# A change to a kernel

A Trainium2 kernel in Tile. Each change is traced through the code before it is run; then its result is given, and at the end why.

## The inputs

From the reference program:

~~~python
D_MODEL = 1024
BATCH = 1
SEQ = 1024
DEPTH = 2
N_MIXERS = 2
RWKV_HEAD = 64
RWKV_HEADS = D_MODEL // RWKV_HEAD
DECAY_LORA = 64
AAA_LORA = 64
MV_LORA = 32
GATE_LORA = 160
GN_EPS = 64e-5
N_RWKV_BRANCHES = 6
ATT_HEADS = 16
QK_HEAD = 64
V_HEAD = 64
Q_LORA = 256
KV_LORA = 128
IDX_HEADS = 8
IDX_DIM = 64
TOPK_MAX = 256
Q_BLOCK = 128
DSA_IN = Q_LORA + KV_LORA + IDX_DIM + IDX_HEADS
REL_BUCKETS = 32
REL_MAX_DIST = 128
D_FF = 2816
CONV_W = 3
DN_ALPHA = (2 * DEPTH) ** 0.25
DN_BETA = (8 * DEPTH) ** -0.25
LN_EPS = 1e-5
kernel_name = "hybrid_rwkv7_dsa_convffn_deepnorm"
~~~

The reference program's inputs, by name, type and shape:

~~~text
x: float32 [1, 1024, 1024]
ln_g: float32 [2, 2, 1024]
ln_b: float32 [2, 2, 1024]
rwkv_mix: float32 [1, 6, 1024]
rwkv_w_rkv: float32 [1, 3, 1024, 1024]
rwkv_w0: float32 [1, 1024]
rwkv_w1: float32 [1, 1024, 64]
rwkv_w2: float32 [1, 64, 1024]
rwkv_a0: float32 [1, 1024]
rwkv_a1: float32 [1, 1024, 64]
rwkv_a2: float32 [1, 64, 1024]
rwkv_v0: float32 [0, 1024]
rwkv_v1: float32 [0, 1024, 32]
rwkv_v2: float32 [0, 32, 1024]
rwkv_g1: float32 [1, 1024, 160]
rwkv_g2: float32 [1, 160, 1024]
rwkv_k_k: float32 [1, 1024]
rwkv_k_a: float32 [1, 1024]
rwkv_r_k: float32 [1, 16, 64]
rwkv_lnx_g: float32 [1, 1024]
rwkv_lnx_b: float32 [1, 1024]
rwkv_w_o: float32 [1, 1024, 1024]
dsa_w_in: float32 [1, 1024, 456]
dsa_q_norm_g: float32 [1, 256]
dsa_kv_norm_g: float32 [1, 128]
dsa_w_uq: float32 [1, 256, 1024]
dsa_w_uk: float32 [1, 16, 64, 128]
dsa_w_uv: float32 [1, 16, 128, 64]
dsa_w_qidx: float32 [1, 256, 512]
dsa_kidx_g: float32 [1, 64]
dsa_kidx_b: float32 [1, 64]
dsa_w_o: float32 [1, 1024, 1024]
rel_bias: float32 [32, 16]
ffn_w_up: float32 [2, 1024, 5632]
ffn_conv_w: float32 [2, 3, 5632]
ffn_conv_b: float32 [2, 5632]
ffn_w_down: float32 [2, 2816, 1024]
~~~

## The kernel

This version passes the check below. Parts that the changes do not touch are left out, as marked.

~~~python
import math
from contextlib import ExitStack, nullcontext
import concourse.bass as bass
import concourse.tile as tile
from concourse import mybir
F32 = mybir.dt.float32
F32R = mybir.dt.float32r
BF16 = mybir.dt.bfloat16
AF = mybir.ActivationFunctionType
ALU = mybir.AluOpType
AX = mybir.AxisListType
D = 1024
T = 1024
KT = 8
E05 = math.exp(-0.5)
ALPHA = 4.0 ** 0.25
LN_EPS = 1e-5
GN_EPS = 64e-5
F_FF = 2816
NF = F_FF // 128
V_MIX, V_W0, V_A0, V_KK, V_KA, V_RK = 0, 48, 56, 64, 72, 80
V_CW, V_CB = 88, 88 + 2 * 3 * 44
V_END = V_CB + 2 * 44
B_LG, B_LB, B_LN = 0, 1, 2
class Ctx:
    pass
def f32(ap):
    return ap.bitcast(F32)
def split(k, raw, hi, lo, hi_eng="a", lo_eng="p"):
    nc = k.nc
    if hi_eng == "a":
        nc.scalar.copy(hi, raw)
    elif hi_eng == "v":
        nc.vector.tensor_copy(hi, raw)
    else:
        nc.gpsimd.tensor_scalar(hi, raw, 1.0, 0.0, ALU.mult, ALU.add)
    eng = nc.vector if lo_eng == "v" else nc.gpsimd
    eng.tensor_tensor(lo, raw, f32(hi), ALU.subtract)
def mm3(k, ps, lhs, rhs, start, stop):
    mm = k.nc.tensor.matmul
    mm(ps, lhs[0], rhs[0], start=start, stop=False)
    mm(ps, lhs[0], rhs[1], start=False, stop=False)
    mm(ps, lhs[1], rhs[0], start=False, stop=stop)
def rstd_of(k, pool, var, n, eps, scale=1.0, tag="rs"):
    nc = k.nc
    ve = pool.tile([128, n], F32, name="ve", tag=tag + "v", bufs=2)
    nc.vector.tensor_scalar(ve, var, scale, eps, ALU.mult, ALU.add)
    rs = pool.tile([128, n], F32, name="rs", tag=tag + "r", bufs=2)
    nc.gpsimd.tensor_tensor(rs, ve, k.mhalf[:, :n], ALU.pow)
    return rs
def layer_norm_rows(k, pool, res, g, b, out):
    nc = k.nc
    st = pool.tile([128, 2, 6], F32, name="st", tag="lnst", bufs=4)
    for h in range(2):
        nc.vector.bn_stats(st[:, h, :], res[h])
    mv = pool.tile([128, 2], F32, name="mv", tag="lnmv", bufs=4)
    nc.vector.bn_aggr(mv, st.rearrange("p a b -> p (a b)"))
    rs = rstd_of(k, pool, mv[:, 1:2], 1, LN_EPS, tag="ln")
    nm = pool.tile([128, 1], F32, name="nm", tag="lnnm", bufs=4)
# ... lines 60 to 64 left out
def load_rows(k, pool, idx, tag, bufs):
    t = pool.tile([128, D], F32, name=f"row{idx}", tag=tag, bufs=bufs)
    k.nc.sync.dma_start(t, k.bvec[idx : idx + 1, :].to_broadcast([128, D]))
    return t
def wsplit(k, u, ap, n=512, lo_eng="v", raw=None):
    raw = (raw or u)("wr")[:, :n]
    lo, hi = u("wl", F32R)[:, :n], u("wh", F32R)[:, :n]
    k.nc.sync.dma_start(raw, ap)
    split(k, raw, hi, lo, "a", lo_eng)
    return hi, lo
def out_z(k, acc, Z, z, g):
    zt = [z(tt, g) for tt in range(4)]
    for i in range(4):
        pt = acc("zt")
        for tt in range(4):
            k.nc.tensor.transpose(pt[:, tt * 128 : (tt + 1) * 128], zt[tt][:, i * 128 : (i + 1) * 128], k.ident)
        split(k, pt, Z[:, 0, i], Z[:, 1, i], "a", "v")
    return Z
def out_proj(k, pool, u, raw, acc, res_tile, Z, w_ap, src, dst, hf, ln_row, row_tag, row_bufs):
    nc = k.nc
    res = {}
    for ch in range(2):
        a = [acc("wo") for _ in range(4)]
        for kt in range(KT):
# ... lines 89 to 93 left out
        for tt in range(4):
# ... lines 95 to 102 left out
    for tt in range(4):
# ... lines 104 to 108 left out
def rwkv(k, src, dst):
    nc, tc = k.nc, k.tc
    with ExitStack() as es:
        P_ = es.enter_context(tc.tile_pool(name="rw", bufs=1))
        PS = es.enter_context(tc.tile_pool(name="rwps", bufs=1, space=bass.MemoryType.PSUM))
        DR = es.enter_context(tc.tile_pool(name="rwdr", bufs=1, space=bass.MemoryType.DRAM))
        zs = DR.tile([T, D], F32, name="zs")
        gsc = DR.tile([2, 160, 512], F32, name="gsc")
        def u(name, dt=F32):
            return P_.tile([128, 512], dt, name=name, tag="u", bufs=k.NU)
        def t(name, dt=F32):
            return P_.tile([128, 512], dt, name=name, tag="t", bufs=5)
        def w4(name, shape):
            return P_.tile(shape, F32, name=name, tag="w", bufs=1)
        def acc(name):
            return PS.tile([128, 512], F32, name=name, tag="acc", bufs=4)
        def mi(name):
            return PS.tile([128, 512], F32, name=name, tag="mi", bufs=1)
        def ud(name):
            return PS.tile([128, 512], F32, name=name, tag="ud", bufs=1)
        def stp(name):
            return PS.tile([128, 512], F32, name=name, tag="st", bufs=2)
        maskA = P_.tile([128, 128], F32, name="maskA")
        nc.sync.dma_start(maskA, k.c_maskA)
        selB = P_.tile([40, 4, 128], F32R, name="selB")
# ... lines 134 to 136 left out
        bsel = P_.tile([128, 2], F32, name="bsel")
        nc.sync.dma_start(bsel, k.c_bsel)
        smask = P_.tile([128, 512], F32, name="smask")
        nc.vector.memset(smask, 1.0)
        nc.vector.memset(smask.rearrange("p (c i) -> p c i", i=64)[:, :, 0:1], 0.0)
        omka = P_.tile([128, 8], F32, name="omka")
        nc.vector.tensor_scalar(omka, k.vec[:, V_KA : V_KA + 8], -1.0, 1.0, ALU.mult, ALU.add)
        omm = P_.tile([128, 48], F32, name="omm")
        nc.vector.tensor_scalar(omm, k.vec[:, V_MIX : V_MIX + 48], -1.0, 1.0, ALU.mult, ALU.add)
        SB = [P_.tile([128, 4, 2, 64], F32, name=f"S{g}") for g in range(2)]
        for z in SB:
            nc.gpsimd.memset(z, 0.0)
        halo = P_.tile([128, 8], F32, name="halo")
# ... lines 150 to 152 left out
        def load_x(hf):
            xT = P_.tile([128, 8, 513], F32, name="xT", tag="xT", bufs=1)
# ... lines 155 to 172 left out
        def mixed(hf, kt, n, xx=None):
            xT = st[hf]["xT"]
            xm, lo, hi = t("xm"), u("xml", F32R), u("xmh", F32R)
            c = V_MIX + 8 * n + kt
            mix = k.vec[:, c : c + 1]
            if xx is not None:
                nc.vector.scalar_tensor_tensor(xm, xx, mix, xT[:, kt, 1:513], ALU.mult, ALU.add)
            else:
                nc.scalar.activation(xm, xT[:, kt, 1:513], AF.Copy, scale=omm[:, c - V_MIX : c - V_MIX + 1])
                nc.vector.scalar_tensor_tensor(xm, xT[:, kt, 0:512], mix, xm, ALU.mult, ALU.add)
            split(k, xm, hi, lo, "a", "p")
            return hi, lo
        def wtile(ap, n=512, lo_eng="v"):
            return wsplit(k, u, ap, n, lo_eng, raw)
        def raw(name):
            return P_.tile([128, 512], F32, name=name, tag="raw", bufs=3)
        def lora1(hf):
# ... lines 190 to 200 left out
            hw = P_.tile([128, 512], F32R, name="hw", tag="hw", bufs=1)
# ... lines 202 to 205 left out
            ha = P_.tile([128, 512], F32R, name="ha", tag="ha", bufs=1)
# ... lines 207 to 229 left out
        def vproj(hf, g):
            a = proj(hf, 2, g, True)
            v = un[hf, g]["v"] = []
            for tt in range(4):
                v.append(P_.tile([128, 512], F32, name="v", tag="v", bufs=4))
                nc.scalar.copy(v[tt], a[tt])
        def slot(ap, x):
            return ap.rearrange("p (c x i) -> p c x i", x=2, i=64)[:, :, x, :]
        def v2(ap):
            return ap.rearrange("p (c i) -> p c i", i=64)
        def lora2(hf, g):
            h_ = st[hf]
            AR = P_.tile([128, 4, 1024], F32, name="AR", tag="AR", bufs=2)
# ... lines 243 to 254 left out
        def decays(hf, g):
            s = un[hf, g]
            AR, sg = s["AR"], s["sg"]
            BK = P_.tile([128, 4, 1024], F32, name="BK", tag="BK", bufs=1)
            PC = P_.tile([128, 4, 8], F32, name="PC", tag="PC", bufs=2)
# ... lines 260 to 277 left out
        def head_sums(ps, src_, i):
            for tt in range(4):
                nc.tensor.matmul(
                    ps[:, tt, 2 * i : 2 * i + 2], src_[:, tt * 128 : (tt + 1) * 128], bsel, start=True, stop=True
                )
        def kproj(hf, g):
            s = un[hf, g]
            AR, BK = s["AR"], s["BK"]
# ... lines 286 to 299 left out
            rn = P_.tile([128, 4, 8], F32, name="rn", tag="rn", bufs=1)
# ... lines 301 to 305 left out
            rnb = P_.tile([40, 512], F32R, name="rnb", tag="rnb", bufs=1)
# ... lines 307 to 313 left out
        def bonus(hf, g):
            s = un[hf, g]
            AR, BK = s["AR"], s["BK"]
            bon = P_.tile([128, 4, 8], F32, name="bon", tag="bon", bufs=2)
# ... lines 318 to 329 left out
        def rproj(hf, g):
            AR = un[hf, g]["AR"]
            a = proj(hf, 0, g, False)
            for i in range(4):
                nc.scalar.copy(slot(AR[:, i], 1), v2(a[i]))
        def prep(hf, g):
            s = un[hf, g]
            AR, BK = s["AR"], s["BK"]
            s["MA"], s["B"] = [], []
            for c in range(8):
                cs = slice(128 * c, 128 * c + 128)
                if c % 4 == 0:
                    MA = P_.tile([128, 4, 8, 128], F32, name="MA", tag="MA", bufs=2)
# ... lines 343 to 353 left out
                B = P_.tile([128, 4, 128], F32, name="B", tag="B", bufs=8)
# ... lines 355 to 359 left out
        def invert(hf, g):
            s = un[hf, g]
            Ln = [m.rearrange("p c a i -> p (c a) i") for m in s["MA"]]
            Lt = P_.tile([128, 32, 32], F32, name="Lt", tag="Lt", bufs=1)
# ... lines 364 to 369 left out
            tmp = P_.tile([128, 256], F32, name="ltmp")
# ... lines 371 to 381 left out
            for sub in range(2):
                L = Ln[sub]
                TX = w4("TX", [128, 32, 32])
# ... lines 385 to 403 left out
        def uv_fill(hf, g, c):
            s = un[hf, g]
            if c == 0:
                s["UV"] = []
                s["lgb"] = [P_.tile([128, 512], F32, name=n, tag=n, bufs=1) for n in ("lg", "lb")]
# ... lines 409 to 413 left out
            UV = P_.tile([128, 8, 64], F32, name="UV", tag="UV", bufs=2)
# ... lines 415 to 422 left out
        def wkv(hf, g, c):
            s = un[hf, g]
            MA, B, AR = s["MA"][c // 4][:, c % 4], s["B"][c], s["AR"]
            q, tt = c % 2, c // 2
            if q == 0:
                s["y"] = P_.tile([128, 512], F32, name="y", tag="y", bufs=2)
            S = SB[g]
            UV = s["UV"].pop(0) if c else uv_fill(hf, g, 0)
# ... lines 431 to 441 left out
            U0 = P_.tile([128, 8, 64], F32, name="U0", tag="U0", bufs=1)
            nc.scalar.copy(U0[64:], sp[:64])
            ups = PS.tile([128, 8, 64], F32, name="ups", tag="ud", bufs=1)
# ... lines 445 to 447 left out
            dps = PS.tile([128, 4, 64], F32, name="dps", tag="ud", bufs=1)
# ... lines 449 to 470 left out
        def gnorm(hf, g, tt):
# ... lines 472 to 474 left out
            mu = P_.tile([128, 8], F32, name="mu", tag="gnm", bufs=3)
# ... lines 476 to 478 left out
            sq = P_.tile([128, 512], F32, name="ysq", tag="tg", bufs=1)
            nc.scalar.activation(sq, y, AF.Square)
            vs = P_.tile([128, 8], F32, name="vs", tag="gvs", bufs=3)
            nc.vector.tensor_reduce(vs, sq.rearrange("p (a v) -> p a v", v=64), AX.X, ALU.add)
            s["gn"] = y, rstd_of(k, P_, vs, 8, GN_EPS, 1.0 / 64, tag="gn")
        def gnorm_out(hf, g, tt, after):
            s = un[hf, g]
            y, rs = s["gn"]
            y3 = y.rearrange("p (a v) -> p a v", v=64)
            z = s["v"][tt]
            with tc.issue_after(after.ins) if after is not None else nullcontext():
                nc.vector.tensor_tensor(y3, y3, rs[:, :, None].to_broadcast([128, 8, 64]), ALU.mult)
                nc.gpsimd.tensor_tensor(y, y, s["lgb"][0], ALU.mult)
                nc.gpsimd.tensor_tensor(z, z, y, ALU.add)
            row = (hf * 4 + tt) * 128
            nc.sync.dma_start(zs[row : row + 128, 512 * g : 512 * g + 512], z)
        def post(hf):
# ... lines 496 to 500 left out
            for j in range(4):
                nc.sync.dma_start(gr[32 * j : 32 * j + 32], gsc[hf, 128:160])
            nc.scalar.copy(gs, gr)
            nc.vector.tensor_tensor(gs[32:64], gr[32:64], f32(gs[32:64]), ALU.subtract)
            nc.vector.tensor_tensor(gs[96:], gr[96:], f32(gs[96:]), ALU.subtract)
            g2 = {}
            def z(tt, g):
                if g not in g2:
                    g2h, g2l = wtile(k.w_g2[:, g * 512 : (g + 1) * 512])
                    g2r, g2s = raw("g2r"), u("g2s", F32R)
                    nc.sync.dma_start(g2r, k.w_g2s[:, g * 512 : (g + 1) * 512])
                    nc.scalar.copy(g2s, g2r)
                    nc.vector.tensor_tensor(g2s[64:], g2r[64:], f32(g2s[64:]), ALU.subtract)
                    g2[g] = g2h, g2l, g2s
                g2h, g2l, g2s = g2[g]
                zt = u("zt")
                row = (hf * 4 + tt) * 128
                tsl = slice(tt * 128, tt * 128 + 128)
                nc.sync.dma_start(zt, zs[row : row + 128, g * 512 : (g + 1) * 512])
                gp = acc("gp")
                mm3(k, gp, (gh[:, tsl], gl[:, tsl]), (g2h, g2l), True, False)
                nc.tensor.matmul(gp, gs[:, tsl], g2s, start=False, stop=True)
                nc.vector.tensor_tensor(zt, zt, gp, ALU.mult)
                return zt
            def prep_z(g, tag, bufs):
                return out_z(k, acc, P_.tile([128, 2, 4, 512], F32R, name="Z", tag=tag, bufs=bufs), z, g)
            def finish(Z):
                out_proj(
                    k, P_, u, raw, acc, lambda: [u("res"), u("res")], Z, k.w_wo, src, dst, hf, B_LN, ("w", "Lt"), 1
                )
            return prep_z, finish
        units = [(hf, g) for hf in range(2) for g in range(2)]
        order = "x0 l0 r0 d0 k0 v0 b0 a0 x1 l1 r1 i0 d1 w0".split()
        def stage(n, i):
            if not 0 <= i < 4:
# ... lines 536 to 541 left out
            elif n == "w":
                for c in range(8):
                    wkv(*un_, c)
            else:
                {"l": lora2, "r": rproj, "d": decays, "k": kproj, "v": vproj, "b": bonus, "a": prep, "i": invert}[n](*un_)
        done = set()
        for j in range(-1, 5):
            for o in order:
                n, i = o[0], j + int(o[1:])
                if (n, i) not in done and i >= 0:
                    done.add((n, i))
                    stage(n, i)
        z0, finish0 = post(0)
# ... lines 555 to 557 left out
        finish0(Z0)
        Z1.append(z1(1, "BK", 1))
        finish1(Z1)
def load_xT(k, pool, src, xh, xl, tmp, psum, keep=None):
    nc = k.nc
    for tt in range(8):
        xr = tmp(f"xr{tt}")
        nc.sync.dma_start(xr, src[tt * 128 : (tt + 1) * 128, :])
        for g in range(2):
            pt = psum("pt")
            for i in range(4):
                kt = 4 * g + i
                nc.tensor.transpose(pt[:, i * 128 : (i + 1) * 128], xr[:, kt * 128 : (kt + 1) * 128], k.ident)
            pv = pt[:, :512].rearrange("p (a b) -> p a b", a=4)
            sl = (slice(None), slice(4 * g, 4 * g + 4), slice(128 * tt, 128 * tt + 128))
            nc.scalar.copy(xh[sl], pv)
            nc.vector.tensor_tensor(xl[sl], pv, f32(xh[sl]), ALU.subtract)
        if keep is not None:
            keep(tt, xr)
def ffn(k, layer, src, dst):
    nc, tc = k.nc, k.tc
    G = 2
    with ExitStack() as es:
        P_ = es.enter_context(tc.tile_pool(name=f"ff{layer}", bufs=1))
        PS = es.enter_context(tc.tile_pool(name=f"ffps{layer}", bufs=1, space=bass.MemoryType.PSUM))
        def w4(name, tag, bufs, dt=F32):
            return P_.tile([128, 1024], dt, name=name, tag=tag, bufs=bufs)
        xh = P_.tile([128, 8, 1024], F32R, name="xh")
        xl = P_.tile([128, 8, 1024], F32R, name="xl")
        acc = {}
        def keep(tt, xr):
            for ch in range(2):
                acc[tt, ch] = P_.tile([128, 512], F32, name=f"acc{tt}_{ch}")
                nc.vector.tensor_scalar(acc[tt, ch], xr[:, ch * 512 : (ch + 1) * 512], ALPHA, None, ALU.mult)
        load_xT(
            k, P_, src, xh, xl, lambda n: w4(n, "tmp", 4),
            lambda n: PS.tile([128, 512], F32, name=n, tag="dd", bufs=4), keep,
        )
        def up(f):
            wr = w4("wr", "wr", 3)
            nc.sync.dma_start(
                wr.rearrange("p (a b) -> p a b", a=8),
                k.w_up[layer].rearrange("(a p) c -> p a c", p=128)[:, :, f * 128 : (f + 1) * 128],
            )
            wh, wl = w4("wuh", "wu", 4, F32R), w4("wul", "wu", 4, F32R)
            split(k, wr, wh, wl, "a", "p")
            ps = PS.tile([128, 1024], F32, name="ups", tag="uu", bufs=2)
            for hf in range(2):
                ts = slice(512 * hf, 512 * hf + 512)
                for kt in range(KT):
                    cs = slice(128 * kt, 128 * kt + 128)
                    mm3(k, ps[:, ts], (wh[:, cs], wl[:, cs]), (xh[:, kt, ts], xl[:, kt, ts]), kt == 0, kt == KT - 1)
            o = w4("cv", "tmp", 4)
# ... lines 611 to 622 left out
        for f in range(NF):
            wd = w4("wd", "wr", 3)
            nc.sync.dma_start(wd, k.w_down[layer, f * 128 : (f + 1) * 128, :])
            gate = up(f)
            val = up(NF + f)
            nc.scalar.activation(gate, gate, AF.Silu)
            nc.vector.tensor_tensor(val, val, gate, ALU.mult)
            hh, hl = w4("hh", "h", 6, F32R), w4("hl", "h", 6, F32R)
            split(k, val, hh, hl, "a", "v")
            wdh, wdl = w4("wdh", "wd", 6, F32R), w4("wdl", "wd", 6, F32R)
            split(k, wd, wdh, wdl, "a", "p")
            hs.append((hh, hl, wdh, wdl))
            if len(hs) == G:
                for tt in range(8):
                    tsl = slice(128 * tt, 128 * tt + 128)
                    for ch in range(2):
                        cs = slice(512 * ch, 512 * ch + 512)
                        ps = PS.tile([128, 512], F32, name="dd", tag="dd", bufs=4)
                        for i, (a, b, c, d) in enumerate(hs):
                            mm3(k, ps, (a[:, tsl], b[:, tsl]), (c[:, cs], d[:, cs]), i == 0, i == G - 1)
                        nc.vector.tensor_tensor(acc[tt, ch], acc[tt, ch], ps, ALU.add)
                hs = []
        lng = load_rows(k, P_, B_LN + 4 * layer + 2, "tmp", 4)
        lnb = load_rows(k, P_, B_LN + 4 * layer + 3, "tmp", 4)
        for tt in range(8):
            r = [acc[tt, 0], acc[tt, 1]]
            layer_norm_rows(k, P_, r, lng, lnb, r)
            for ch in range(2):
                nc.sync.dma_start(dst[tt * 128 : (tt + 1) * 128, ch * 512 : (ch + 1) * 512], r[ch])
def dsa(k, src, dst):
    nc, tc = k.nc, k.tc
    TOPK = 256
    NEG = -1e30
    with ExitStack() as es:
        P_ = es.enter_context(tc.tile_pool(name="ds", bufs=1))
        PS = es.enter_context(tc.tile_pool(name="dsps", bufs=1, space=bass.MemoryType.PSUM))
        DR = es.enter_context(tc.tile_pool(name="dsdr", bufs=1, space=bass.MemoryType.DRAM))
        zs = DR.tile([T, D], F32, name="zs")
        def u(name, dt=F32):
            return P_.tile([128, 512], dt, name=name, tag="u", bufs=6)
        def tagged(tag, bufs, cols=512):
            return lambda name, dt=F32: P_.tile([128, cols], dt, name=name, tag=tag, bufs=bufs)
        qr, qw, qs_, cm_, ph_, ol_ = tagged("qr", 2), tagged("qw", 4), tagged("qs", 2), tagged("cm", 3, 256), tagged("ph", 3), tagged("ols", 1)
        def w4(name, shape=(128, 1024), dt=F32):
            return P_.tile(list(shape), dt, name=name, tag="tmp", bufs=8)
        def acc(name):
            return PS.tile([128, 512], F32, name=name, tag="l", bufs=4)
        def big(name, shape):
            return P_.tile(list(shape), F32R, name=name, tag="big", bufs=3)
        def small(name, n, dt=F32, bufs=4):
            return P_.tile([128, n], dt, name=name, tag=name, bufs=bufs)
        XTh = P_.tile([128, 4, 1024], F32R, name="XTh")
        XTl = P_.tile([128, 4, 1024], F32R, name="XTl")
        kv = P_.tile([128, 8, 128], F32, name="kv")
        widx = P_.tile([128, 8, 8], F32, name="widx")
        rows = {}
        def x_load(tt):
            rows[tt] = []
            for g in range(2):
                xr = u("xr")
                nc.sync.dma_start(xr, src[tt * 128 : tt * 128 + 128, 512 * g : 512 * g + 512])
                rows[tt].append(xr)
        x_load(0)
        win = []
        for kt in range(KT):
            if kt in (2, 5):
                x_load(kt // 2)
            wt = w4("win", (128, 2, 512), F32R)
            raw = qr("wr")
            nc.sync.dma_start(raw[:, :456], k.w_in[kt * 128 : (kt + 1) * 128, :])
            split(k, raw[:, :456], wt[:, 0, :456], wt[:, 1, :456], "a", "pv"[kt % 2])
            win.append(wt)
        grow = tagged("ph", 3)("grow")
        nc.sync.dma_start(grow, k.dsa_rows[0:1, :].to_broadcast([128, 512]))
        xt, hts = {}, {}
        def x_T(tt):
            if tt % 2 == 0:
                xt[tt // 2] = big("X", (128, 2, 8, 256))
            X = xt[tt // 2]
            for g in range(2):
                pt = acc("pt")
                for i in range(4):
                    nc.tensor.transpose(
                        pt[:, i * 128 : (i + 1) * 128], rows[tt][g][:, i * 128 : (i + 1) * 128], k.ident
                    )
                pv = pt.rearrange("p (a b) -> p a b", a=4)
                sl = (slice(4 * g, 4 * g + 4), slice(128 * (tt % 2), 128 * (tt % 2) + 128))
                nc.scalar.copy(X[:, 0, sl[0], sl[1]], pv)
                nc.vector.tensor_tensor(X[:, 1, sl[0], sl[1]], pv, f32(X[:, 0, sl[0], sl[1]]), ALU.subtract)
        def w_in(t8):
            X = xt[t8 // 2]
            ps = acc("win")
            tsl = slice(128 * (t8 % 2), 128 * (t8 % 2) + 128)
            for kt in range(KT):
                mm3(
                    k, ps[:, :456], (X[:, 0, kt, tsl], X[:, 1, kt, tsl]), (win[kt][:, 0, :456], win[kt][:, 1, :456]),
                    kt == 0, kt == KT - 1,
                )
            va = small("va", 3)
            junk = u("junk")
            nc.scalar.activation(junk[:, :256], ps[:, :256], AF.Square, scale=1.0 / 16, accum_out=va[:, 0:1])
            nc.scalar.activation(
                junk[:, 256:384], ps[:, 256:384], AF.Square, scale=128.0 ** -0.5, accum_out=va[:, 1:2]
            )
            st = small("st", 6)
            nc.vector.bn_stats(st, ps[:, 384:448])
            mv = small("mv", 2)
            nc.vector.bn_aggr(mv, st)
            nc.vector.tensor_scalar(va[:, 0:2], va[:, 0:2], 1e-6, None, ALU.add)
            nc.vector.tensor_scalar(va[:, 2:3], mv[:, 1:2], LN_EPS, None, ALU.add)
            rs = small("rs3", 3)
            nc.gpsimd.tensor_tensor(rs, va, k.mhalf[:, :3], ALU.pow)
            hn = hts[t8] = u("hn")
            nc.vector.scalar_tensor_tensor(hn[:, :256], ps[:, :256], rs[:, 0:1], grow[:, :256], ALU.mult, ALU.mult)
            nc.vector.scalar_tensor_tensor(
                hn[:, 256:384], ps[:, 256:384], rs[:, 1:2], grow[:, 256:384], ALU.mult, ALU.mult
            )
            nc.vector.tensor_scalar(hn[:, 384:448], ps[:, 384:448], mv[:, 0:1], rs[:, 2:3], ALU.subtract, ALU.mult)
            nc.vector.tensor_scalar(widx[:, t8, :], ps[:, 448:456], 8.0 ** -0.5 * 0.125, None, ALU.mult)
            nc.vector.tensor_tensor(hn[:, 384:448], hn[:, 384:448], grow[:, 384:448], ALU.mult)
            nc.vector.tensor_tensor(hn[:, 384:448], hn[:, 384:448], grow[:, 448:512], ALU.add)
            nc.vector.tensor_copy(hn[:, 448:512], hn[:, 384:448])
            return nc.gpsimd.tensor_scalar(kv[:, t8], hn[:, 256:384], 1.0, 0.0, ALU.mult, ALU.add)
        def h_T(t8):
            pt = acc("ht")
            for i in range(4):
                nc.tensor.transpose(pt[:, i * 128 : (i + 1) * 128], hts[t8][:, i * 128 : (i + 1) * 128], k.ident)
            pv = pt.rearrange("p (a b) -> p a b", a=4)
            ksl = slice(128 * t8, 128 * t8 + 128)
            nc.scalar.copy(XTh[:, :, ksl], pv)
            nc.vector.tensor_tensor(XTl[:, :, ksl], pv, f32(XTh[:, :, ksl]), ALU.subtract)
        def w_in_steps(t0):
            for tt in range(t0, t0 + 4):
                if tt + 2 < 8 and tt + 2 not in rows:
                    x_load(tt + 2)
                x_T(tt)
                if tt > t0:
                    last_[0] = w_in(tt - 1)
                if tt > t0 + 1:
                    h_T(tt - 2)
                yield
            w_in(t0 + 3)
            h_T(t0 + 2)
            yield
            h_T(t0 + 3)
        last_ = [None]
        for _ in w_in_steps(0):
            pass
        last = last_[0]
        toep = P_.tile([128, 16, 256], F32, name="toep")
        nc.sync.dma_start(toep, k.toep)
        c31 = P_.tile([128, 16], F32, name="c31")
        nc.sync.dma_start(c31, k.c31[0:1, :].to_broadcast([128, 16]))
        for h in range(0, 16, 2):
            with tc.issue_after(last.ins):
                nc.gpsimd.tensor_tensor(
                    toep[:, h : h + 2], toep[:, h : h + 2], c31[:, h : h + 2, None].to_broadcast([128, 2, 256]),
                    ALU.subtract,
                )
        wuv = P_.tile([128, 16, 64], F32, name="wuv")
        nc.sync.dma_start(wuv, k.w_uv)
        cmask = P_.tile([128, 256], F32, name="cmask")
        nc.gpsimd.memset(cmask, 0.0)
        nc.gpsimd.affine_select(
            cmask[:, 128:], cmask[:, 128:], pattern=[[-1, 128]], compare_op=ALU.is_ge, fill=NEG, base=0,
            channel_multiplier=1,
        )
        wq = []
        for kt in range(2):
            wq.append(wsplit(k, qw, k.w_qidx[kt * 128 : (kt + 1) * 128, :], raw=qr))
        QS = {}
        def qidx(lo, n):
            QS[lo] = big("QS", (128, 8, n))
            for m in range(4):
                cs = slice(128 * m, 128 * m + 128)
                ps = acc("qi")
                for kt in range(2):
                    mm3(
                        k, ps[:, :n], (wq[kt][0][:, cs], wq[kt][1][:, cs]),
                        (XTh[:, kt, lo : lo + n], XTl[:, kt, lo : lo + n]), kt == 0, kt == 1,
                    )
                for j in range(2):
                    q_, pj = QS[lo][:, 2 * m + j], ps[64 * j : 64 * j + 64, :n]
                    nc.scalar.copy(q_[:64], pj)
                    if j:
                        nc.scalar.copy(q_[64:], pj)
                        nc.vector.tensor_tensor(q_[64:], pj, f32(q_[64:]), ALU.subtract)
                    else:
                        nc.vector.tensor_tensor(q_[64:], pj, f32(q_[:64]), ALU.subtract)
        sc = {}
        def indexer(b):
            W = 128 * (b + 1)
            s = P_.tile([128, W], F32, name=f"sc{b}")
            sc[b] = s
            lo = 256 if b < 4 else 512
            qs = slice(128 * b - lo, 128 * b - lo + 128)
            for n0 in range(0, W, 512):
                n1 = min(W, n0 + 512)
                n = n1 - n0
                for h in range(8):
                    ps = acc("si")
                    q_ = QS[lo][:, h, qs]
                    nc.tensor.matmul(ps[:, :n], q_, XTh[:, 3, n0:n1], start=True, stop=False)
                    nc.tensor.matmul(ps[:, :n], q_, XTl[:, 3, n0:n1], start=False, stop=True)
                    r = u("relu")
                    nc.scalar.activation(r[:, :n], ps[:, :n], AF.Relu)
                    if h == 0:
                        nc.vector.tensor_scalar(s[:, n0:n1], r[:, :n], widx[:, b, 0:1], None, ALU.mult)
                    else:
                        nc.vector.scalar_tensor_tensor(
                            s[:, n0:n1], r[:, :n], widx[:, b, h : h + 1], s[:, n0:n1], ALU.mult, ALU.add
                        )
            nc.gpsimd.affine_select(
                s[:, W - 128 :], s[:, W - 128 :], pattern=[[-1, 128]], compare_op=ALU.is_ge, fill=-3e38, base=0,
                channel_multiplier=1,
            )
        I32 = mybir.dt.int32
        def topk(blocks):
            nb = len(blocks)
            tag = f"_{blocks[0]}"
            def tiny(name, dt=F32):
                return P_.tile([128, nb], dt, name=name + tag)
            junk = P_.tile([128, 1024], BF16, name="cj", tag="cj", bufs=1)
            pf, cand, cnt, sel = tiny("pf"), tiny("cand"), tiny("cnt"), tiny("sel", I32)
            need = tiny("need")
            def count(keys, thr, op, out):
                for i, key in enumerate(keys):
                    nc.vector.tensor_scalar(
                        junk[:, : key.shape[1]], key, thr if isinstance(thr, float) else thr[:, i : i + 1], None, op,
                        ALU.add, accum_out=out[:, i : i + 1],
                    )
            full, top = [sc[b] for b in blocks], []
            for i, key in enumerate(full):
                W = key.shape[1]
                top.append(P_.tile([128, 1024], BF16, name="top", tag=f"top{i}", bufs=1)[:, :W])
                nc.scalar.copy(top[i], key.bitcast(BF16).rearrange("p (a b) -> p a b", b=2)[:, :, 1])
            count(top, 0.0, ALU.is_ge, cnt)
            nc.vector.tensor_scalar(sel, cnt, TOPK - 0.5, None, ALU.is_ge)
            nc.vector.tensor_scalar(pf.bitcast(I32), sel, 1.0, None, ALU.subtract)
            nc.vector.tensor_scalar(cand.bitcast(I32), pf.bitcast(I32), 1 << 30, None, ALU.bitwise_xor)
            for bit in range(30, -1, -1):
                count(top if bit >= 16 else full, cand, ALU.is_ge, cnt)
                nc.vector.tensor_scalar(sel, cnt, TOPK - 0.5, float(1 << bit), ALU.is_lt, ALU.mult)
                nc.vector.scalar_tensor_tensor(
                    cand.bitcast(I32), sel, (1 << bit) >> 1, cand.bitcast(I32), ALU.bitwise_xor, ALU.bitwise_xor
                )
                yield
            pf = cand
            count(full, pf, ALU.is_gt, cnt)
            nc.vector.tensor_scalar(need, cnt, -1.0, float(TOPK), ALU.mult, ALU.add)
            for i, b in enumerate(blocks):
                W = sc[b].shape[1]
                eq, cum = w4("eq"), w4("cum")
                nc.vector.tensor_scalar(eq[:, :W], sc[b], pf[:, i : i + 1], None, ALU.is_equal)
                nc.vector.tensor_tensor_scan(cum[:, :W], eq[:, :W], eq[:, :W], 0.0, ALU.add, ALU.max)
                nc.vector.scalar_tensor_tensor(
                    eq[:, :W], cum[:, :W], need[:, i : i + 1], eq[:, :W], ALU.is_le, ALU.mult
                )
                nc.vector.scalar_tensor_tensor(sc[b], sc[b], pf[:, i : i + 1], eq[:, :W], ALU.is_gt, ALU.add)
                nc.vector.tensor_scalar(sc[b], sc[b], 1.0, -NEG, ALU.subtract, ALU.mult)
                yield
        qa = {}
        def qabs(pr, g):
            Q = big("Q", (128, 2, 8, 256))
            qa[pr, g] = Q
            ts = slice(256 * pr, 256 * pr + 256)
            for m2 in (2 * g, 2 * g + 1):
                raw, lo, hi = qr("wr"), qw("wl", F32R), qw("wh", F32R)
                nc.sync.dma_start(
                    raw.rearrange("p (a b) -> p a b", a=2),
                    k.w_uq.rearrange("(a p) c -> p a c", p=128)[:, :, 256 * m2 : 256 * m2 + 256],
                )
                split(k, raw, hi, lo, "a", "p")
                kr, kl, kh = qr("ukr"), qw("ukl", F32R), qw("ukh", F32R)
                nc.sync.dma_start(kr, k.w_uk[:, 512 * m2 : 512 * m2 + 512])
                split(k, kr, kh, kl, "a", "p")
                for mm_ in range(2):
                    m = 2 * m2 + mm_
                    ps = acc("q")
                    for kt in range(2):
                        c0 = 256 * kt + 128 * mm_
                        mm3(
                            k, ps[:, :256], (hi[:, c0 : c0 + 128], lo[:, c0 : c0 + 128]), (XTh[:, kt, ts], XTl[:, kt, ts]),
                            kt == 0, kt == 1,
                        )
                    s = qs_("qs", F32R)
                    nc.scalar.activation(s[:64, :256], ps[:64, :256], AF.Copy, scale=0.125)
                    nc.vector.scalar_tensor_tensor(
                        s[64:, :256], ps[:64, :256], 0.125, f32(s[:64, :256]), ALU.mult, ALU.subtract
                    )
                    nc.scalar.activation(s[64:, 256:], ps[64:, :256], AF.Copy, scale=0.125)
                    nc.scalar.activation(s[:64, 256:], ps[64:, :256], AF.Copy, scale=0.125)
                    nc.vector.scalar_tensor_tensor(
                        s[64:, 256:], ps[64:, :256], 0.125, f32(s[64:, 256:]), ALU.mult, ALU.subtract
                    )
                    pa = acc("qa")
                    for j in range(2):
                        c0 = 128 * (2 * mm_ + j)
                        rs_ = s[:, 256 * j : 256 * j + 256]
                        o = pa[:, 256 * j : 256 * j + 256]
                        nc.tensor.matmul(o, kh[:, c0 : c0 + 128], rs_, start=True, stop=False)
                        nc.tensor.matmul(o, kl[:, c0 : c0 + 128], rs_, start=False, stop=True)
                    pv = pa.rearrange("p (a b) -> p a b", a=2)
                    hl = slice(2 * (m % 4), 2 * (m % 4) + 2)
                    split(k, pv, Q[:, 0, hl, :], Q[:, 1, hl, :], "a", "v")
        live = {}
        def logits(b, g, g4):
            W = 128 * (b + 1)
            near = min(W, 256)
            far = W - near
            Q = qa[b // 2, g]
            qs = slice(128 * (b % 2), 128 * (b % 2) + 128)
            if g4 == 0:
                live[b, g] = [small("sums", 8)]
            sums = live[b, g][0]
            pt = live[b, g, g4] = []
            for h4 in range(4):
                h = 4 * (2 * g + g4) + h4
                p = w4("p")
                mn = small("mn", 4, bufs=8)
                cm = cm_("cm")
                mk = sc[b][:, far:] if b >= 2 else cmask[:, 256 - near :]
                nc.gpsimd.tensor_tensor(cm[:, :near], mk, toep[:, h, 256 - near :], ALU.add)
                segs = []
                for n0 in range(0, W, 512):
                    n1 = min(W, n0 + 512)
                    ps = acc("lg")
                    mm3(
                        k, ps[:, : n1 - n0], (Q[:, 0, h % 8, qs], Q[:, 1, h % 8, qs]), (XTh[:, 2, n0:n1], XTl[:, 2, n0:n1]),
                        True, True,
                    )
                    if n0 < far:
                        e = min(n1, far)
                        segs.append((n0, e, ps[:, : e - n0], sc[b][:, n0:e]))
                    if n1 > far:
                        a = max(n0, far)
                        segs.append((a, n1, ps[:, a - n0 : n1 - n0], cm[:, a - far : n1 - far]))
                for i, (a, e, pv, mv_) in enumerate(segs):
                    nc.vector.tensor_tensor_reduce(
                        p[:, a:e], pv, mv_, -1.0, 3e38 if i == 0 else mn[:, i - 1 : i], ALU.add, ALU.min,
                        mn[:, i : i + 1],
                    )
                n = len(segs)
                nc.scalar.activation(
                    p[:, :W], p[:, :W], AF.Exp, bias=mn[:, n - 1 : n], scale=-1.0, accum_out=sums[:, h % 8 : h % 8 + 1]
                )
                pt.append(p)
        def values(b, g, g4):
            pt = live[b, g, g4]
            if g4 == 0:
                live[b, g].append(PS.tile([128, 512], F32, name="ops", tag="o", bufs=1))
            sums, ops = live[b, g]
            ol = PS.tile([128, 512], F32, name="ol", tag="ol", bufs=1)
            for kt in range(b + 1):
                tp = PS.tile([128, 512], F32, name="tp", tag="tp", bufs=2)
                for h4 in range(4):
                    nc.tensor.transpose(tp[:, 128 * h4 : 128 * h4 + 128], pt[h4][:, 128 * kt : 128 * kt + 128], k.ident)
                ph = ph_("ph")
                nc.scalar.copy(ph, tp)
                nc.tensor.matmul(ol, kv[:, kt], ph, start=kt == 0, stop=kt == b)
            ols = ol_("ols")
            nc.scalar.copy(ols, ol)
            for h4 in range(4):
                c0 = 64 * (4 * g4 + h4)
                nc.tensor.matmul(
                    ops[:, c0 : c0 + 64], ols[:, 128 * h4 : 128 * h4 + 128], wuv[:, 4 * (2 * g + g4) + h4, :], start=True,
                    stop=True,
                )
            if g4 == 1:
                ri = small("ri", 8)
                nc.vector.reciprocal(ri, sums)
                zt = P_.tile([128, 512], F32, name="z", tag="z", bufs=2)
                nc.vector.tensor_tensor(
                    zt.rearrange("p (a v) -> p a v", v=64), ops.rearrange("p (a v) -> p a v", v=64),
                    ri[:, :, None].to_broadcast([128, 8, 64]), ALU.mult,
                )
                nc.sync.dma_start(zs[128 * b : 128 * b + 128, 512 * g : 512 * g + 512], zt)
        def post(hf):
            def z(tt, g):
                zt = u("zt")
                row = (hf * 4 + tt) * 128
                nc.sync.dma_start(zt, zs[row : row + 128, 512 * g : 512 * g + 512])
                return zt
            def res():
                r = w4("res")
                return [r[:, :512], r[:, 512:]]
            Z = [out_z(k, acc, big("Z", (128, 2, 4, 512)), z, g) for g in range(2)]
            out_proj(k, P_, u, None, acc, res, Z, k.w_wo2, src, dst, hf, B_LN + 4, ("tmp", "tmp"), 8)
        units = [(2 * pr + bb, g, g4) for pr in range(4) for g in range(2) for bb in range(2) for g4 in range(2)]
        def attention(u0, u1, n1):
            for n in range(u0, u1):
                if n == 0:
                    qabs(0, 0)
                    yield
                    logits(*units[0])
                if n % 4 == 1 and n // 4 < 7:
                    qabs((n // 4 + 1) // 2, (n // 4 + 1) % 2)
                    yield
                if n + 1 < n1:
                    logits(*units[n + 1])
                    yield
                values(*units[n])
                yield
        def index(*blocks):
            for b in blocks:
                indexer(b)
                yield
        def interleave(main, n, side, m):
            done = 0
            for i, _ in enumerate(main):
                want = min(m, -(-m * (i + 1) // n))
                while done < want and next(side, side) is not side:
                    done += 1
            for _ in side:
                pass
        def chain(*gens):
            for g in gens:
                yield from g
        def once(f, *args):
            f(*args)
            yield
        qidx(256, 256)
        indexer(2)
        indexer(3)
        interleave(
            chain(w_in_steps(4), once(qidx, 512, 512), index(4, 5), attention(0, 7, 8)), 26, topk([2, 3]), 33,
        )
        interleave(chain(attention(7, 8, 9), index(6, 7), attention(8, 15, 16)), 20, topk([4, 5]), 33)
        interleave(attention(15, 23, 24), 18, topk([6, 7]), 33)
        for _ in attention(23, 24, 25):
            pass
        post(0)
        for _ in attention(24, 32, 32):
            pass
        post(1)
_INS = ["x", "w_rkv", "w_l1", "w_w2", "w_a2", "w_g2", "w_g2s", "w_wo", "w_up", "w_down", "w_in", "w_qidx", "w_uq", "w_uk", "w_uv", "w_wo2", "toep", "c31",
        "dsa_rows", "vecs", "bvec", "c_ident", "c_maskA",
        "c_selB", "c_bsel"]
_BUCKET_STARTS = [0, 1, 2, 3, 4, 5, 6, 7, 8, 9, 10, 11, 12, 13, 14, 15, 16, 19, 21, 24, 27, 31, 35, 40, 46, 52, 59, 67,
                  77, 87, 99, 113]
def host_layout(i):
    import numpy as np
    A = lambda n: np.asarray(i[n])
# ... lines 1066 to 1075 left out
    o["w_down"] = A("ffn_w_down")
    o["w_in"] = A("dsa_w_in")[0]
    o["w_qidx"] = A("dsa_w_qidx")[0]
    o["w_uq"] = A("dsa_w_uq")[0]
    uk = A("dsa_w_uk")[0].transpose(1, 0, 2).reshape(64, 2048)
# ... lines 1081 to 1085 left out
    rb = A("rel_bias")
    o["toep"] = rb[bucket].transpose(0, 2, 1)
    o["c31"] = rb[31:32]
    o["dsa_rows"] = np.concatenate(
        [A("dsa_" + n)[0] for n in ("q_norm_g", "kv_norm_g", "kidx_g", "kidx_b")]
# ... lines 1091 to 1105 left out
    o["c_maskA"] = np.tile(np.concatenate([lt, le], 1), (2, 1))
# ... lines 1107 to 1115 left out
def setup(tc, args, es):
# ... lines 1117 to 1121 left out
    C = es.enter_context(tc.tile_pool(name="consts", bufs=1))
    k.ident = C.tile([128, 128], F32, name="ident")
    k.nc.sync.dma_start(k.ident, k.c_ident)
    k.vec = C.tile([128, V_END], F32, name="vec")
    k.nc.sync.dma_start(k.vec, k.vecs)
    k.mhalf = C.tile([128, 16], F32, name="mhalf")
    k.nc.gpsimd.memset(k.mhalf, -0.5)
    return k
def trunk(tc, *args):
    with ExitStack() as es:
        k = setup(tc, args[:-1], es)
        out = args[-1]
        DR = es.enter_context(tc.tile_pool(name="scratch", bufs=1, space=bass.MemoryType.DRAM))
        x1, x2, x3 = (DR.tile([T, D], F32, name=f"x{i}") for i in (1, 2, 3))
        rwkv(k, k.x, x1)
        ffn(k, 0, x1, x2)
        dsa(k, x2, x3)
        ffn(k, 1, x3, out)
def kernel(**inputs):
# ... lines 1141 to 1145 left out
    host = host_layout(inputs)
    nc = _bacc.Bacc("TRN2", target_bir_lowering=False, num_devices=1)
    arrays, args = {}, []
    for name in _INS:
        a = _np.ascontiguousarray(host[name])
        arrays[f"in_{name}_dram"] = a
        args.append(nc.dram_tensor(f"in_{name}_dram", a.shape, _mybir.dt.from_np(a.dtype), kind="ExternalInput").ap())
    args.append(nc.dram_tensor("out_0_dram", (T, D), F32, kind="ExternalOutput").ap())
    with _tile.TileContext(nc) as tc:
        trunk(tc, *args)
    r = _run(nc, [arrays], core_ids=[0])
    return r.results[0]["out_0_dram"].reshape(1, T, D)
~~~

## The check

Each version is built for the chip and then run in the instruction-level simulator with its race detector on. The run must end, and the outputs must be finite and agree with the reference within bounds. A version can fail by a data race, a semaphore race, a deadlock, NaN or inf, wrong values, a read of memory that it has not written, or a refusal by the build. The simulator fills memory that was never written with NaN and refuses most reads of bytes that still belong to an earlier tile. Tile gives a tile its slot at its first write; tiles of one tag take their slots in the order in which the code first writes them, while other ready work may be reordered; a deadlock over slots is found when the kernel is built. The race detector takes semaphore waits and drains, with what follows from them, as order. Queue order serves between TensorE's matmuls and transposes, except in the row-tile case below; on another engine it does not order a compute instruction's write after an earlier compute instruction's read, whatever the distance. It also counts as data races, when nothing orders them, two engines on one PSUM bank and 32-partition quadrant, reads included; two matmuls from different row tiles of one tiling mode into one bank and quadrant; and two Pool instructions in which different Q7 cores both read or both write the same 16 partitions, the cores being counted from each operand's start partition. A wait on an engine's compute instruction covers its earlier compute instructions. Most reads of SBUF or PSUM bytes last written under another tensor's name are refused, padding included.

## Change 1, to the kernel above

~~~diff
--- before.py
+++ after.py
@@ -751,30 +751,26 @@
             ksl = slice(128 * t8, 128 * t8 + 128)
             nc.scalar.copy(XTh[:, :, ksl], pv)
             nc.vector.tensor_tensor(XTl[:, :, ksl], pv, f32(XTh[:, :, ksl]), ALU.subtract)
-        def w_in_steps(t0):
-            for tt in range(t0, t0 + 4):
+        def w_in_steps(first, last):
+            for tt in range(first, last):
                 if tt + 2 < 8 and tt + 2 not in rows:
                     x_load(tt + 2)
-                x_T(tt)
-                if tt > t0:
-                    last_[0] = w_in(tt - 1)
-                if tt > t0 + 1:
+                if tt < 8:
+                    x_T(tt)
+                if 0 <= tt - 1 < 8:
+                    done[0] = w_in(tt - 1)
+                if 0 <= tt - 2 < 8:
                     h_T(tt - 2)
                 yield
-            w_in(t0 + 3)
-            h_T(t0 + 2)
-            yield
-            h_T(t0 + 3)
-        last_ = [None]
-        for _ in w_in_steps(0):
+        done = [None]
+        for _ in w_in_steps(0, 6):
             pass
-        last = last_[0]
         toep = P_.tile([128, 16, 256], F32, name="toep")
         nc.sync.dma_start(toep, k.toep)
         c31 = P_.tile([128, 16], F32, name="c31")
         nc.sync.dma_start(c31, k.c31[0:1, :].to_broadcast([128, 16]))
         for h in range(0, 16, 2):
-            with tc.issue_after(last.ins):
+            with tc.issue_after(done[0].ins):
                 nc.gpsimd.tensor_tensor(
                     toep[:, h : h + 2], toep[:, h : h + 2], c31[:, h : h + 2, None].to_broadcast([128, 2, 256]),
                     ALU.subtract,
@@ -915,16 +911,21 @@
                     nc.vector.scalar_tensor_tensor(
                         s[64:, 256:], ps[64:, :256], 0.125, f32(s[64:, 256:]), ALU.mult, ALU.subtract
                     )
-                    pa = acc("qa")
-                    for j in range(2):
-                        c0 = 128 * (2 * mm_ + j)
-                        rs_ = s[:, 256 * j : 256 * j + 256]
-                        o = pa[:, 256 * j : 256 * j + 256]
-                        nc.tensor.matmul(o, kh[:, c0 : c0 + 128], rs_, start=True, stop=False)
-                        nc.tensor.matmul(o, kl[:, c0 : c0 + 128], rs_, start=False, stop=True)
-                    pv = pa.rearrange("p (a b) -> p a b", a=2)
-                    hl = slice(2 * (m % 4), 2 * (m % 4) + 2)
-                    split(k, pv, Q[:, 0, hl, :], Q[:, 1, hl, :], "a", "v")
+                    if m > 4 * g:
+                        absorb(*ready)
+                    ready = Q, m, s, kh, kl
+            absorb(*ready)
+        def absorb(Q, m, s, kh, kl):
+            pa = acc("qa")
+            for j in range(2):
+                c0 = 128 * (2 * (m % 2) + j)
+                rs_ = s[:, 256 * j : 256 * j + 256]
+                o = pa[:, 256 * j : 256 * j + 256]
+                nc.tensor.matmul(o, kh[:, c0 : c0 + 128], rs_, start=True, stop=False)
+                nc.tensor.matmul(o, kl[:, c0 : c0 + 128], rs_, start=False, stop=True)
+            pv = pa.rearrange("p (a b) -> p a b", a=2)
+            hl = slice(2 * (m % 4), 2 * (m % 4) + 2)
+            split(k, pv, Q[:, 0, hl, :], Q[:, 1, hl, :], "a", "v")
         live = {}
         def logits(b, g, g4):
             W = 128 * (b + 1)
@@ -973,13 +974,18 @@
                 live[b, g].append(PS.tile([128, 512], F32, name="ops", tag="o", bufs=1))
             sums, ops = live[b, g]
             ol = PS.tile([128, 512], F32, name="ol", tag="ol", bufs=1)
-            for kt in range(b + 1):
-                tp = PS.tile([128, 512], F32, name="tp", tag="tp", bufs=2)
-                for h4 in range(4):
-                    nc.tensor.transpose(tp[:, 128 * h4 : 128 * h4 + 128], pt[h4][:, 128 * kt : 128 * kt + 128], k.ident)
-                ph = ph_("ph")
-                nc.scalar.copy(ph, tp)
-                nc.tensor.matmul(ol, kv[:, kt], ph, start=kt == 0, stop=kt == b)
+            ph = {}
+            for kt in range(b + 2):
+                if kt <= b:
+                    tp = PS.tile([128, 512], F32, name="tp", tag="tp", bufs=2)
+                    for h4 in range(4):
+                        nc.tensor.transpose(
+                            tp[:, 128 * h4 : 128 * h4 + 128], pt[h4][:, 128 * kt : 128 * kt + 128], k.ident
+                        )
+                    ph[kt] = ph_("ph")
+                    nc.scalar.copy(ph[kt], tp)
+                if kt:
+                    nc.tensor.matmul(ol, kv[:, kt - 1], ph[kt - 1], start=kt == 1, stop=kt == b + 1)
             ols = ol_("ols")
             nc.scalar.copy(ols, ol)
             for h4 in range(4):
@@ -1012,8 +1018,6 @@
         def attention(u0, u1, n1):
             for n in range(u0, u1):
                 if n == 0:
-                    qabs(0, 0)
-                    yield
                     logits(*units[0])
                 if n % 4 == 1 and n // 4 < 7:
                     qabs((n // 4 + 1) // 2, (n // 4 + 1) % 2)
@@ -1041,11 +1045,14 @@
         def once(f, *args):
             f(*args)
             yield
+        win_rest = w_in_steps(6, 10)
         qidx(256, 256)
+        next(win_rest)
         indexer(2)
+        next(win_rest)
         indexer(3)
         interleave(
-            chain(w_in_steps(4), once(qidx, 512, 512), index(4, 5), attention(0, 7, 8)), 26, topk([2, 3]), 33,
+            chain(win_rest, once(qabs, 0, 0), once(qidx, 512, 512), index(4, 5), attention(0, 7, 8)), 25, topk([2, 3]), 33,
         )
         interleave(chain(attention(7, 8, 9), index(6, 7), attention(8, 15, 16)), 20, topk([4, 5]), 33)
         interleave(attention(15, 23, 24), 18, topk([6, 7]), 33)
~~~

### Trace

1. The diff, hunk by hunk.
   - `w_in_steps(first, last)`: one guarded loop replaces the loop and tail. It touches tags `u` (6), `big` (3), `l` (4 PSUM), XTh/XTl, kv and widx. `last_` becomes `done`.
   - The first call is `w_in_steps(0, 6)`. The `toep` subtractions go behind `done[0].ins`.
   - `qabs`: the second product moves to `absorb`, one `m` late. Tags `qs` (2), `qw` (4), `l`, `big`.
   - `values`: the `ol` matmul lags one `kt` behind the transposes. Tags `tp` (2), `ph` (3), `ol` (1).
   - `attention`: `qabs(0, 0)` and its yield are removed.
   - Driver: `win_rest = w_in_steps(6, 10)` is stepped around `indexer(2)`; the chain becomes `win_rest, once(qabs, 0, 0), once(qidx, 512, 512), ...` with n = 25.

2. Coverage of `w_in_steps`.
   - Trips 0 to 5 run x_T(0..5), w_in(0..4), h_T(0..3).
   - Trip 6 runs x_T(6), w_in(5), h_T(4). Trip 7 runs x_T(7), w_in(6), h_T(5). Trip 8 runs w_in(7), h_T(6). Trip 9 runs h_T(7).
   - Each index 0..7 occurs once. `qidx(256, 256)` reads XTh columns 256..511, which come from h_T(2) and h_T(3), both issued. `indexer(3)` reads keys 0..511, also written. `qidx(512, 512)` follows trip 9, so columns 512..1023 are written before it.

3. `done[0]` is the return value of `w_in(4)`, the Pool `tensor_scalar` into kv, so `.ins` exists. `interleave` assigns its own local `done`, so the names do not collide.

4. Tag `u`, six slots: can trips 4 and 5 block?
   - Before trip 4, rows 4 and 5 hold four slots and hn2 one; the junk of w_in(2) is dead. `x_load(6)` takes one slot and its second tile waits for x_T(4), which needs no `u` slot.
   - w_in(3) then needs junk and hn3. Rows 5 and 6 plus hn2 are five; junk takes the sixth, and hn3 takes it over after the two Square activations. h_T(2) then frees hn2.
   - During `indexer(2)`, the live tiles are rows 7 (two) and hn5, which leaves three for `relu`. This tag does not block.

5. Tag `tmp`, eight slots: the `win` tiles fill all eight until w_in(7). w_in(7) is in the first chain item. The first `eq`/`cum` and the first `p` come later, so they can be placed.

6. Tag `big`, three slots, in code order of first write: X0, X1, X2, QS256, X3, Q(0,0), QS512, Q(0,1).
   - QS256 takes X0's slot after w_in(1), and X3 takes X1's after w_in(3).
   - Q(0,0) takes X2's after w_in(5). QS512 can take the slot of QS256 after `indexer(3)`.
   - By lifetimes alone these fit. The order Q(0,0) before QS512 is new and matters in step 10.

7. `values`, b = 0: kt = 0 transposes and copies ph[0]; kt = 1 multiplies kv[:, 0] with start and stop both true. For b = 7: kt = 8 multiplies kv[:, 7] with stop true, and kt = 1 has start.
   - At most ph[kt] and ph[kt-1] are live, two of three slots. `tp` is freed by the copy. The PSUM group in `ol` stays alone in its bank.

8. `absorb`, g = 0: m = 0 sets `ready`; m = 1 absorbs 0; m = 2 absorbs 1; m = 3 absorbs 2; the tail absorbs 3. `m % 2` equals the former `mm_`.
   - `qs` holds s(m) and s(m-1), two of two slots.
   - `qw` at the second m2: new hi and lo take the slots of the old pair after the m = 1 matmuls, while old kh and kl stay live. New kh and kl wait for absorb(1).
   - Does absorb(1) wait on them? It needs s(1), old kh and kl, and a PSUM tile after the m = 2 `q` tile, which uses only new hi and lo. It can run ahead of the blocked split, so this hazard closes within `qabs`.

9. Who holds `qw` when `qabs(0, 0)` begins?
   - `qw` is `tagged("qw", 4)`. Before the indexer, `wq.append(wsplit(k, qw, ..., raw=qr))` runs for kt = 0 and 1. `wsplit` takes `u("wl", F32R)` and `u("wh", F32R)` from it, so two calls make four tiles: all four slots.
   - `qidx` reads them by `wq[kt][0][:, cs], wq[kt][1][:, cs]`. It is called twice, with (256, 256) and (512, 512), so all four stay live until the matmuls of `qidx(512, 512)`.
   - In the old order that call preceded `attention`, which opened with `qabs(0, 0)`, so the slots were released first. Now `once(qabs, 0, 0)` precedes `once(qidx, 512, 512)`.

10. Can reordering let `qidx(512, 512)` go first?
   - The first split of `qabs(0, 0)` writes `hi`, a fifth `qw` tile, and needs a release from `wq`. That release depends on the matmuls of `qidx(512, 512)`.
   - Those matmuls first write `acc("qi")` tiles of tag `l`. Earlier in the code, `qabs` first writes `acc("q")` of the same tag, through `mm3` whose operands are `hi` and `lo`. First writes within a tag keep code order, so `qi` cannot be placed before `q`.
   - `q` waits for `hi`, `hi` waits for a `qw` slot, the slot waits for `qidx(512, 512)`, and that waits behind `q`. The cycle is closed.
   - A second cycle goes through `big`: QS512 must be first written after Q(0,0), whose first write is the split in `absorb`, which also depends on `hi`.
   - Neither cycle depends on timing. A slot over deadlock is found when the kernel is built.

11. Pace: the chain yields 2 + 1 + 1 + 2 + 16 = 22 times against n = 25. `interleave` drains the remaining top-k steps afterwards, and units 0..7 cover only b = 0 and 1, which do not read `sc[2]`. The count is harmless. New operands keep engine and memory of the old ones: `absorb` and the `ol` matmuls read SBUF and write PSUM.

12. Weighing: coverage, `u`, `tmp`, `ph` and `qs` close. The `qw` cycle is certain on every schedule and is met at the build, before any simulation. The forecast is a deadlock over slots, with `qabs(0, 0)` waiting for `wq` tiles that the later `qidx(512, 512)` must release.

Verdict before the run: it deadlocks (chance of passing: 3 in 100).

### Result

The version deadlocked.

~~~text
DeadlockException: Deadlock detected!
Tile wr_14166 (needed by I-14169, InstDMACopy from kernel.py::887) is waiting for a slot of tag 'qr' of pool 'ds' (bufs=2); all of that tag's slots are held by ukr_14127, wr_14121.
Tile wh_14123 (needed by I-14125, InstTensorCopy from kernel.py::32) is waiting for a slot of tag 'qw' of pool 'ds' (bufs=4); all of that tag's slots are held by wh_13735, wh_13741, wl_13734, wl_13740.
Tile cm_14527 (needed by I-14528, InstTensorTensor from kernel.py::946) is waiting for a slot of tag 'cm' (without tag= or offset=, a tile's tag is its name) of pool 'ds' (bufs=3); all of that tag's slots are held by cm_14497, cm_14507, cm_14517.
If the tiles on a line above must be live at the same time, raise bufs= for their tag or give some of them another tag.
  line 1161, in kernel: with _tile.TileContext(nc) as tc:
~~~

## Trying a fix

Steps 9 and 10 found it: wh_14123 is the fifth qw tile, and the four holders, wh_13735 to wl_13740, are wq. The qr and cm lines follow from that stall. Repair: issue qidx(512, 512) before qabs(0, 0), still ahead of index(4, 5).

~~~diff
--- before.py
+++ after.py
@@ -1053,5 +1053,5 @@
         indexer(3)
         interleave(
-            chain(win_rest, once(qabs, 0, 0), once(qidx, 512, 512), index(4, 5), attention(0, 7, 8)), 25, topk([2, 3]), 33,
+            chain(win_rest, once(qidx, 512, 512), once(qabs, 0, 0), index(4, 5), attention(0, 7, 8)), 25, topk([2, 3]), 33,
         )
         interleave(chain(attention(7, 8, 9), index(6, 7), attention(8, 15, 16)), 20, topk([4, 5]), 33)
~~~

With the swap, the last readers of wq precede the fifth qw tile, so its slot can be released. In big, QS512 takes X2's slot after w_in(5), Q(0,0) takes QS256's or X3's, and Q(0,1) the other. The 22 yields, two qs slots and three ph slots are unchanged. The remaining risk is a second fault behind the deadlock, in the lagged absorb or the split w_in_steps; steps 4, 7 and 8 argue against one. Chance of passing: 90 in 100.

The patched version passed the check.

The pass confirms that no deadlock over slots remains and that nothing else fails the check; it does not test the `big` link of step 10 alone, nor the version on a chip. The swap cures the fault: the last readers of `wq` now come before `hi`. It gives up the early place of `qabs(0, 0)` ahead of `qidx(512, 512)`. A tag for `wq` of its own might keep that place, at a cost in SBUF; nothing printed shows that the room is there.

## Why change 1 failed

Tiles of one tag are first written in the order in which the code writes them, as the check states, and a slot comes free only after its tile's last reader. When no other slot of the tag can come free first, a call that needs a slot of a full tag must therefore not stand ahead of that reader if the reader is itself queued behind the call, here through the tag `l`: `acc("q")` before `acc("qi")`. Before the change, `once(qidx, 512, 512)` preceded `attention`, where `qabs(0, 0)` stood.

On a chip. The build stops while the instructions are being ordered, so no program exists and nothing reaches a chip.

The trace in hindsight. The verdict was right. Steps 9 and 10 decided it and hold in what they say of `qw` and of tag `l`. The message confirms the holders and the waiting `hi` tile, but names neither the `l` link nor a link through `big`, and no run tested those apart. Step 10 is wrong to call the `big` link a second cycle: the order of Q(0,0) before QS512 is real, but `wq` is released by the matmuls of `qidx(512, 512)`, which write four `qi` tiles, as many as `l` has slots. Only the copies and subtractions after them write QS512, so the wait for QS512 does not by itself hold `wq`; a cycle needs tag `l` as well. The recounts hold: 22 yields against 25, two live `ph` tiles, two `qs` tiles. The patched version keeps the delayed `absorb`, the lagged `ol` matmul and the stepped `win_rest`, so the doubts of steps 4, 5, 7 and 8 are settled for the check. It puts QS512 before Q(0,0) in `big`, so it does not test the changed order of step 6.

To carry over. When a change moves a call earlier, list the tiles of every tag it writes that are still held for a later call. If they leave fewer slots than the moved call needs at once, check whether that later call is queued behind the moved one, for instance through another shared tag such as that of a PSUM accumulator.
